# A change to a kernel

A Trainium2 kernel in Tile for eight cores. Each change is traced through the code before it is run; then its result is given, and at the end why.

## The inputs

From the reference program:

~~~python
D_MODEL = 1024
BATCH = 1
SEQ = 4096
DEPTH = 1
CHUNK = 64
GLA_WIDTH = D_MODEL // 2
GLA_HEADS = 4
GLA_DV = GLA_WIDTH // GLA_HEADS
GLA_DK = GLA_DV // 2
GLA_KW = GLA_HEADS * GLA_DK
GLA_LOWRANK = 16
GLA_GATE_NORM = 16.0
HG_WIDTH = D_MODEL // 2
HG_EXPAND = 128
HG_HEADS = HG_WIDTH // HG_EXPAND
HG_DK = HG_EXPAND
HG_DV = HG_WIDTH // HG_HEADS
IN_WIDTHS = [GLA_KW, GLA_KW, GLA_WIDTH, GLA_WIDTH, GLA_LOWRANK,
             HG_WIDTH, HG_WIDTH, HG_WIDTH, HG_WIDTH, 2 * D_MODEL]
IN_TOTAL = int(sum(IN_WIDTHS))
IN_SPLITS = [int(s) for s in np.cumsum(IN_WIDTHS)[:-1]]
EPS = 1e-6
LB_FLOOR = 1e-30
kernel_name = "hybrid_gla_hgrn2_chunk_causal_adaln"
_drawn_inputs = setup_float32
def setup_float32(seed: int = 0) -> dict:
    key = jax.random.key(0)
    ks = jax.random.split(key, 16)
    D = D_MODEL
    nrm = jax.random.normal
    f32 = jnp.float32
    return {
        "x": nrm(ks[0], (BATCH, SEQ, D), f32),
        "c": nrm(ks[1], (BATCH, D), f32),
        "norm_w": 1.0 + 0.02 * nrm(ks[2], (DEPTH, D), f32),
        "ada_w": nrm(ks[3], (DEPTH, D, 3 * D), f32) * D ** -0.5,
        "ada_b": 0.02 * nrm(ks[4], (DEPTH, 3 * D), f32),
        "w_in": nrm(ks[5], (DEPTH, D, IN_TOTAL), f32) * D ** -0.5,
        "gla_wa2": nrm(ks[6], (DEPTH, GLA_LOWRANK, GLA_KW), f32) * GLA_LOWRANK ** -0.5,
        "gla_ba": 0.1 * nrm(ks[7], (DEPTH, GLA_KW), f32),
        "gla_norm_w": 1.0 + 0.02 * nrm(ks[8], (DEPTH, GLA_DV), f32),
        "hgrn_gamma": nrm(ks[9], (DEPTH, HG_WIDTH), f32),
        "hgrn_norm_w": 1.0 + 0.02 * nrm(ks[10], (DEPTH, HG_DV), f32),
        "merge_b": 0.02 * nrm(ks[11], (DEPTH, 2 * D), f32),
        "w_up_gla": nrm(ks[12], (DEPTH, GLA_WIDTH, D), f32) * GLA_WIDTH ** -0.5,
        "w_up_hgrn": nrm(ks[13], (DEPTH, HG_WIDTH, D), f32) * HG_WIDTH ** -0.5,
        "w_out": nrm(ks[14], (DEPTH, D, D), f32) * D ** -0.5,
        "final_norm_w": 1.0 + 0.02 * nrm(ks[15], (D,), f32),
    }
def setup_float32(seed=0):
    import zlib
    import numpy as np
    out = dict(_drawn_inputs(seed))
    spreads = {}
    factors = {'norm_w': 4.44,
     'gla_ba': 2.875,
     'gla_norm_w': 8.0,
     'hgrn_norm_w': 8.0,
     'merge_b': 8.0,
     'final_norm_w': 2.846}
    for name, (base, spread) in spreads.items():
        noise = np.random.default_rng([zlib.crc32(name.encode()), seed]).standard_normal(out[name].shape)
        drawn = base * np.exp(spread * noise) if base else spread * noise
        out[name] = __import__('jax').numpy.asarray(drawn.astype(out[name].dtype))
    for name, factor in factors.items():
        out[name] = (out[name] * factor).astype(out[name].dtype)
    return out
def setup_inputs():
    return {k: jnp.asarray(v).astype(jnp.bfloat16) for k, v in setup_float32(0).items()}
~~~

## The kernel

This version passes the check below.

~~~python
import math
from contextlib import ExitStack
import ml_dtypes
import numpy as np
import concourse.bass as bass
from concourse import mybir
from concourse.kernels.custom_comms.operand import DstId, remote_transfer
from concourse.libnrt import PhysicalAddress, get_dma_mask_from_physical, logical_to_physical_core_id
F32 = mybir.dt.float32
BF16 = mybir.dt.bfloat16
ACT = mybir.ActivationFunctionType
ALU = mybir.AluOpType
ET = mybir.EngineType
P = 128
NB = 4
GROUPS = [list(range(8))]
C_GQ, C_GK, C_GV, C_GZ, C_LR, C_HQ, C_HF, C_HI, C_HZ, C_MG = (
    0, 256, 512, 1024, 1536, 1552, 2064, 2576, 3088, 3600)
LN_SHIFT = 50
def input_shard_spec():
    return {
        "x": (None, ("core_a", "core_b", "hbm"), None),
        "c": (None, ("core_a", "core_b", "hbm")),
        "ada_w": (None, ("core_a", "core_b", "hbm"), None),
    }
def _consts():
    ident = np.eye(P, dtype=np.float32)
    l = np.arange(P)
    tri = ((l[:, None] // 64 == l[None, :] // 64) & (l[:, None] > l[None, :])).astype(np.float32)
    ind = (l[:, None] // 64 == np.arange(2)[None, :]).astype(np.float32)
    ones = np.ones((P, P), np.float32)
    onehot = np.zeros((P, 8, 32), np.float32)
    onehot[:, np.arange(8), np.arange(8) // 3] = 1.0
    return np.concatenate([ident, tri, tri / 16, ones, ind, ind / 16, onehot.reshape(P, 256)],
                          axis=1).astype(ml_dtypes.bfloat16)
def kernel(tc, ins, outs):
    nc = tc.nc
    out = outs[0][:, :, :].flatten_outer_dims()
    ctab = nc.inline_tensor(_consts(), name="ctab")
    before = (np.arange(8)[None, :] < np.arange(8)[:, None]).astype(np.float32)
    ptab = nc.inline_tensor((np.arange(P)[:, None] % 64 == np.arange(P)[None, :] % 64).astype(np.float32), name="ptab")
    mtab = nc.inline_tensor(np.concatenate([before, 1 - before], axis=1), name="mtab")
    w_in = ins["w_in"][0, :, :].rearrange("(t p) c -> p t c", p=P)
    x_dr = ins["x"][0, :, :].rearrange("(b p) d -> p b d", p=P)
    ada = ins["ada_w"][0, :, :]
    def after(inst, dep, sync=False):
        cls = mybir.DependencyClass.Sync if sync else mybir.DependencyClass.NoSync
        tc.add_manual_dep(inst.ins, dep.ins.name,
                          mybir.DependencyInfo(cls, mybir.DependencyReason.DATA), reason="order")
    with ExitStack() as es:
        def pool(name, bufs=1, stack=es, **kw):
            return stack.enter_context(tc.tile_pool(name=name, bufs=bufs, **kw))
        es.enter_context(tc.manual_schedule(engines={ET.PE, ET.Activation, ET.DVE, ET.SP}))
        cst = pool("cst")
        wp = pool("wp", 8)
        dram = pool("dram", space=bass.MemoryType.DRAM)
        es4, es2, es1 = ExitStack(), ExitStack(), ExitStack()
        proj = pool("proj", stack=es4, reuse_waits="tile", side="right")
        st = pool("st", stack=es2, reuse_waits="tile", side="right")
        ps = pool("ps", 8, space=bass.MemoryType.PSUM)
        def bank(dtype=F32, name="bank"):
            return ps.tile([P, 512], dtype, name=name, tag="ps")
        def ctile(shape, dtype, name):
            return cst.tile(shape, dtype, name=name)
        wt = {}
        def wtile(n, cw, rows=8):
            wt[n] = wp.tile([P, rows, cw], BF16, name="w_" + n, tag="w" if cw > 16 else "wlr",
                            bufs=8 if cw > 16 else 1)
            return wt[n]
        def wload(n, cw, src, rows=8):
            return nc.sync.dma_start(out=wtile(n, cw, rows)[:], in_=src)
        es0 = ExitStack()
        early = pool("early", stack=es0)
        xs = ctile([P, NB, 1024], BF16, "xs")
        adaw = early.tile([P, 3072], BF16, name="adaw")
        whf = wtile("hf", 512)
        cT = ctile([P, 1], BF16, "cT")
        ck = ctile([P, 772], BF16, "ck")
        early_p = ctile([32, P], BF16, "early_p")
        nc.sync.dma_start(out=xs[:, 0, 0:768], in_=x_dr[:, 0, 0:768])
        nc.scalar.preload_act_table_set("natural_log_exp_and_others")
        nc.scalar.dma_start(out=cT[:], in_=ins["c"][0, :].rearrange("(p o) -> p o", o=1))
        nc.scalar.dma_start(out=early_p[24:32, :], in_=ins["norm_w"][0, :].rearrange("(t p) -> t p", p=P))
        nc.gpsimd.dma_start(out=early_p[0:24, :], in_=ins["ada_b"][0, :].rearrange("(t p) -> t p", p=P))
        for i in range(2):
            nc.sync.dma_start(out=adaw[:, i * 1024:(i + 1) * 1024], in_=ada[:, i * 1024:(i + 1) * 1024])
        nc.sync.dma_start(out=xs[:, 0, 768:1024], in_=x_dr[:, 0, 768:1024])
        nc.sync.dma_start(out=ck[:, 0:P], in_=ctab[:, 0:P])
        nc.sync.dma_start(out=xs[:, 1, :], in_=x_dr[:, 1, :])
        def load_hf(t, n):
            return nc.sync.dma_start(out=whf[:, t:t + n, :], in_=w_in[:, t:t + n, C_HF:C_HF + 512])
        load_hf(0, 1)
        load_hf(1, 1)
        idle = early.tile([P, 512], BF16, name="idle")
        nc.vector.memset(idle[:], 0.0)
        scratch = bank()
        def keep_warm(n):
            for _ in range(n):
                nc.tensor.matmul(scratch[:], lhsT=idle[:, 0:P], rhs=idle[:], start=True, stop=True)
        ident, tri, tri16, ones = (ck[:, i * P:(i + 1) * P] for i in range(4))
        ind, ind16 = ck[:, 512:514], ck[:, 514:516]
        onehot = ck[:, 516:772].rearrange("p (h m) -> p h m", h=8)
        small = ctile([18, P], BF16, "small")
        nc.gpsimd.dma_start(out=small[0:16, :], in_=ins["merge_b"][0, :].rearrange("(t p) -> t p", p=P))
        nc.gpsimd.dma_start(out=small[16:17, :], in_=ins["gla_norm_w"][0:1, :])
        nc.gpsimd.dma_start(out=small[17:18, :], in_=ins["hgrn_norm_w"][0:1, :])
        def const_col(v, name):
            t = ctile([P, 1], F32, name)
            nc.vector.memset(t[:], v)
            return t
        epsb = const_col(1e-6, "epsb")
        oneb = const_col(1.0, "oneb")
        lnb = const_col(1e-30 * 2.0 ** LN_SHIFT, "lnb")
        sclg = const_col(math.log(64 ** -0.5), "sclg")
        sclh = const_col(math.log(128 ** -0.5), "sclh")
        ce = ctile([P, 1], F32, "ce")
        nc.scalar.activation(ce[:], cT[:], ACT.Exp, scale=-1.0)
        nc.vector.tensor_scalar_add(ce[:], ce[:], 1.0)
        nc.vector.reciprocal(ce[:], ce[:])
        cact = ctile([P, 1], BF16, "cact")
        nc.vector.tensor_mul(cact[:], ce[:], cT[:])
        mod_mine = ctile([P, 16], F32, "mod_mine")
        mod_all = ctile([P, 9, 16], F32, "mod_all")
        smT = ctile([P, 50], F32, "smT")
        hnw = ctile([P, 1], F32, "hnw")
        mbh = ctile([P, 16], F32, "mbh")
        payt = ctile([P, 398], F32, "pay")
        ssx = ctile([P, NB, 2], F32, "ssx")
        rx = ctile([P, NB], F32, "rx")
        hT = ctile([P, 8, 512], BF16, "hT")
        modf = ctile([P, 16], F32, "modf")
        s1 = ctile([P, 8], F32, "s1")
        tps = {}
        def square_act(b, i, cs):
            junk = early.tile([P, 1024], BF16, name="junk", bufs=2)
            nc.scalar.activation(junk[:, cs], xs[:, b, cs], ACT.Square, accum_out=ssx[:, b, i:i + 1])
        def square_dve(b, i, cs):
            junk = early.tile([P, 1024], BF16, name="junkv", bufs=2)
            nc.vector.scalar_tensor_tensor(junk[:, cs], xs[:, b, cs], 1.0, xs[:, b, cs], ALU.mult, ALU.mult,
                                           accum_out=ssx[:, b, i:i + 1])
        def mean_eps(b):
            nc.vector.tensor_scalar(ssx[:, b, 0:1], ssx[:, b, 0:1], 1.0 / 1024, 1e-6, ALU.mult, ALU.add)
            return ssx[:, b, 0:1]
        def square_rows(b):
            square_act(b, 1, slice(640, 1024))
            square_dve(b, 0, slice(0, 640))
            return mean_eps(b)
        def mod_cols(pp, c0, n):
            return [nc.tensor.matmul(pp[:, i:i + 1], lhsT=adaw[:, (c0 + i) * P:(c0 + i + 1) * P], rhs=cact[:],
                                     start=True, stop=True) for i in range(n)]
        keep_warm(8)
        mp = bank()
        mod_mm = mod_cols(mp, 0, 16)
        square_act(0, 0, slice(0, 768))
        rest = mean_eps(0)
        square_act(0, 1, slice(768, 1024))
        nc.vector.tensor_copy(mod_mine[:], mp[:, 0:16])
        with tc.collective(replica_groups=GROUPS, shared_outs=[mod_all[:, 0:8, :]], sems=1) as cc:
            inc = cc.remote_dma_broadcast_einops(mod_all[:, 0:8, :], mod_mine[:], remote_sem=cc.sems[0],
                                                 repeat="R p f -> S p R f")
            mod_trigger = cc.last_trigger
            cc.wait_inc(cc.sems[0], inc, acquire=[mod_all[:, 0:8, :]])
        sp = bank(BF16)
        nc.tensor.transpose(sp[:, 0:32], early_p[:], ident[0:32, 0:32])
        nc.vector.tensor_copy(smT[:, 0:32], sp[:, 0:32])
        nc.vector.tensor_copy(mod_all[:, 8, :], sp[:, 0:16])
        after(load_hf(2, 1), mod_mm[8], sync=True)
        load_hf(3, 1)
        load_hf(4, 2)
        nc.sync.dma_start(out=xs[:, 2, :], in_=x_dr[:, 2, :])
        load_hf(6, 2)
        nc.sync.dma_start(out=xs[:, 3, :], in_=x_dr[:, 3, :])
        wload("lr", 16, w_in[:, :, C_LR:C_LR + 16])
        wload("gk", 256, w_in[:, :, C_GK:C_GK + 256])
        nc.sync.dma_start(out=adaw[:, 2048:3072], in_=ada[:, 2048:3072])
        wa2 = ctile([81, 256], BF16, "wa2")
        nc.gpsimd.memset(wa2[:], 0.0)
        for j in range(3):
            after(nc.gpsimd.dma_start(out=wa2[32 * j:32 * j + 16, :], in_=ins["gla_wa2"][0, :, :]), mod_trigger)
        after(nc.gpsimd.dma_start(out=wa2[80:81, :], in_=ins["gla_ba"][0:1, :]), mod_trigger)
        nc.sync.dma_start(out=ck[:, P:772], in_=ctab[:, P:772])
        for n, c0, cw in [("gv", C_GV, 512), ("hi", C_HI, 512)]:
            wload(n, cw, w_in[:, :, c0:c0 + cw])
        pid = nc.sync.partition_id()
        maskt = ctile([P, 16], F32, "maskt")
        nc.sync.dma_start(
            out=maskt[:], in_=mtab[bass.ds(pid, 1), :].partition_broadcast(P).rearrange("p a b -> p (a b)"))
        for n, c0, cw in [("gq", C_GQ, 256), ("hq", C_HQ, 512), ("gz", C_GZ, 512), ("hz", C_HZ, 512)] + [
                ("mg%d" % i, C_MG + 512 * i, 512) for i in range(4)]:
            wload(n, cw, w_in[:, :, c0:c0 + cw])
        for n, k in (("ug", "w_up_gla"), ("uh", "w_up_hgrn")):
            wload(n, 1024, ins[k][0, :, :].rearrange("(t p) c -> p t c", p=P), rows=4)
        wo_dr = ins["w_out"][0, :, :].rearrange("(t p) c -> p t c", p=P)
        for i in range(2):
            wload("o%d" % i, 512, wo_dr[:, :, i * 512:(i + 1) * 512])
        fnw = ctile([P, 1024], BF16, "fnw")
        nc.sync.dma_start(out=fnw[:], in_=ins["final_norm_w"][:].partition_broadcast(P))
        def rstd_rows(b, rest):
            r = rx[:, b:b + 1]
            nc.scalar.activation(r, ssx[:, b, 1:2], ACT.Ln, scale=1.0 / 1024, bias=rest)
            nc.scalar.activation(r, r, ACT.Exp, scale=-0.5)
        diags = {}
        def diag_rows(b):
            diags[b] = early.tile([P, P], BF16, name="diag", bufs=2)
            nc.vector.tensor_scalar_mul(diags[b][:], ident, rx[:, b:b + 1])
        def transpose_rows(b):
            tps[b] = [ps.tile([P, 4, P], F32, name="tps", tag="ps") for _ in range(2)]
            for t in range(8):
                nc.tensor.matmul(tps[b][t // 4][:, t % 4, :], lhsT=xs[:, b, t * P:(t + 1) * P], rhs=diags[b][:],
                                 start=True, stop=True)
        def modulate(b, ts=range(8)):
            cols = slice(b * P, (b + 1) * P)
            for t in ts:
                src = tps[b][t // 4][:, t % 4, :]
                if t >= 4:
                    nc.scalar.activation(hT[:, t, cols], src, ACT.Identity, scale=s1[:, t:t + 1],
                                         bias=modf[:, t:t + 1])
                else:
                    nc.vector.tensor_scalar(hT[:, t, cols], src, s1[:, t:t + 1], modf[:, t:t + 1],
                                            ALU.mult, ALU.add)
        rstd_rows(0, rest)
        diag_rows(0)
        keep_warm(2)
        transpose_rows(0)
        keep_warm(1)
        square_act(1, 1, slice(0, 1024))
        nc.vector.tensor_reduce(modf[:], mod_all[:].rearrange("p r f -> p f r"), mybir.AxisListType.X, ALU.add)
        nc.vector.scalar_tensor_tensor(s1[:], modf[:, 8:16], 1.0, smT[:, 24:32], ALU.add, ALU.mult)
        modulate(0, range(4))
        rstd_rows(1, epsb[:])
        modulate(0, range(4, 8))
        diag_rows(1)
        sfp = pool("sfp", stack=es1, side="right", reuse_waits="tile")
        sf = [sfp.tile([P, 512], F32, name="sf%d" % b, bufs=1) for b in range(NB)]
        hf_ps = {}
        def hf(b, ts):
            if b not in hf_ps:
                hf_ps[b] = bank()
            for t in ts:
                nc.tensor.matmul(hf_ps[b][:], lhsT=hT[:, t, b * P:(b + 1) * P], rhs=whf[:, t, :],
                                 start=(t == 0), stop=(t == 7))
        def forget(b):
            nc.scalar.activation(sf[b][:], hf_ps[b][:], ACT.Sigmoid)
        hf(0, range(4))
        transpose_rows(1)
        hf(0, range(4, 6))
        modulate(1, range(6))
        rest = square_rows(2)
        rstd_rows(2, rest)
        diag_rows(2)
        modulate(1, range(6, 8))
        hf(1, range(6))
        hf(0, range(6, 8))
        transpose_rows(2)
        modulate(2, range(6))
        rest = square_rows(3)
        rstd_rows(3, rest)
        diag_rows(3)
        modulate(2, range(6, 8))
        hf(1, range(6, 8))
        hf(2, range(4))
        transpose_rows(3)
        modulate(3)
        nc.scalar.preload_act_table_set("sigmoid_and_others")
        hf(2, range(4, 8))
        hf(3, range(8))
        for b in range(4):
            forget(b)
        nc.scalar.preload_act_table_set("natural_log_exp_and_others")
        gp = bank()
        mod_cols(gp, 16, 8)
        sp2 = bank(BF16)
        nc.tensor.transpose(sp2[:, 0:18], small[:], ident[0:18, 0:18])
        nc.vector.tensor_copy(smT[:, 32:50], sp2[:, 0:18])
        nc.vector.tensor_copy(payt[:, 390:398], gp[:, 0:8])
        nc.vector.tensor_scalar_mul(hnw[:], smT[:, 49:50], -1.0)
        nc.vector.tensor_scalar_mul(mbh[:], smT[:, 32:48], 0.5)
        es0.close()
        def proj_nat(b, n, c0, cw):
            pp = bank()
            for t in range(8):
                nc.tensor.matmul(pp[:, 0:cw], lhsT=hT[:, t, b * P:(b + 1) * P], rhs=wt[n][:, t, c0:c0 + cw],
                                 start=(t == 0), stop=(t == 7))
            return pp
        def proj_T(n, c0, m):
            pp = bank()
            for t in range(8):
                nc.tensor.matmul(pp[0:m, :], lhsT=wt[n][:, t, c0:c0 + m], rhs=hT[:, t, :],
                                 start=(t == 0), stop=(t == 7))
            return pp
        ph = pool("ph", 2, stack=es1, reuse_waits="tile")
        sring = pool("sring", 3, stack=es1, reuse_waits="tile")
        lh = [ph.tile([P, 512], BF16, name="lh%d" % b, bufs=1) for b in range(NB)]
        lg = [ph.tile([P, 512], BF16, name="lg%d" % b, bufs=1) for b in range(2)]
        zs = proj.tile([P, 8, 512], BF16, name="zs")
        qx = proj.tile([P, 6, 512], BF16, name="qx")
        Sbf = proj.tile([P, 8, 6, P], BF16, name="Sbf")
        pay = payt[:, 0:384].bitcast(BF16)
        decay = ctile([P, 8, 6], F32, "decay")
        cumG = ctile([P, 8, 6], F32, "cumG")
        ecum = ctile([P, 8, 6], F32, "ecum")
        glr = st.tile([81, 512], BF16, name="glr")
        kraw = ph.tile([P, NB, 256], BF16, name="kraw", bufs=1)
        nc.gpsimd.memset(glr[:], 1.0)
        def lnf(b):
            lf32 = ph.tile([P, 512], F32, name="lf32")
            nc.scalar.activation(lf32[:], sf[b][:], ACT.Ln, scale=2.0 ** LN_SHIFT, bias=lnb[:])
            nc.vector.tensor_scalar_add(lh[b][:], lf32[:], -LN_SHIFT * math.log(2.0))
        def ypair(g):
            yp = bank()
            for i in range(2):
                b = 2 * g + i
                nc.tensor.matmul(yp[:, i * 256:(i + 1) * 256], lhsT=glr[:, b * P:(b + 1) * P], rhs=wa2[:],
                                 start=True, stop=True)
            ya = ph.tile([P, 512], F32, name="ya")
            nc.scalar.activation(ya[:], yp[:], ACT.Abs)
            nc.scalar.activation(ya[:], ya[:], ACT.Exp, scale=-1.0)
            nc.scalar.activation(ya[:], ya[:], ACT.Ln, bias=oneb[:])
            nc.vector.scalar_tensor_tensor(lg[g][:], yp[:], 0.0, ya[:], ALU.min, ALU.subtract)
        state, vbuf = {}, {}
        def decays(b):
            lgb = lg[b // 2][:, (b % 2) * 256:(b % 2) * 256 + 256]
            gh = bank()
            nc.tensor.matmul(gh[:], lhsT=tri, rhs=lh[b][:], start=True, stop=True)
            gg = bank()
            nc.tensor.matmul(gg[:, 0:256], lhsT=tri16, rhs=lgb, start=True, stop=True)
            for h in range(4):
                nc.tensor.matmul(gg[:, 256 + 2 * h:258 + 2 * h], lhsT=lh[b][:, h * P:(h + 1) * P], rhs=ind,
                                 start=True, stop=True)
            for h in range(2):
                nc.tensor.matmul(gg[:, 264 + 2 * h:266 + 2 * h], lhsT=lgb[:, h * P:(h + 1) * P], rhs=ind16,
                                 start=True, stop=True)
            eh = ph.tile([P, 512], F32, name="eh")
            nc.scalar.activation(eh[:], gh[:], ACT.Exp, bias=sclh[:])
            eg = ph.tile([P, 256], F32, name="eg")
            nc.scalar.activation(eg[:], gg[:, 0:256], ACT.Exp, bias=sclg[:])
            gend = gg[:, 256:268].rearrange("p (h c) -> p c h", c=2)
            nc.scalar.activation(decay[:, 2 * b:2 * b + 2, :], gend, ACT.Exp)
            kh = ph.tile([P, 512], BF16, name="kh")
            nc.vector.scalar_tensor_tensor(kh[:], sf[b][:], 1.0, eh[:], ALU.subtract, ALU.mult)
            kg = ph.tile([P, 256], BF16, name="kg")
            nc.vector.tensor_mul(kg[:], kraw[:, b, :], eg[:])
            for c in range(2):
                n = 2 * b + c
                if n == 0:
                    nc.vector.tensor_copy(cumG[:, 0, :], gend[:, 0, :])
                else:
                    nc.vector.tensor_add(cumG[:, n, :], cumG[:, n - 1, :], gend[:, c, :])
            state[b] = dict(kh=kh, kg=kg)
        def keys(g):
            pk = bank()
            for i in range(2):
                b = 2 * g + i
                for t in range(8):
                    nc.tensor.matmul(pk[:, i * 256:(i + 1) * 256], lhsT=hT[:, t, b * P:(b + 1) * P],
                                     rhs=wt["gk"][:, t, :], start=(t == 0), stop=(t == 7))
            nc.vector.tensor_copy(kraw[:, 2 * g:2 * g + 2, :], pk[:].rearrange("p (a k) -> p a k", a=2))
        def vals(b, n, dst):
            pv = proj_nat(b, n, 0, 512)
            v = ph.tile([P, 512], BF16, name=dst)
            nc.scalar.copy(v[:], pv[:])
            vbuf[b, dst] = v
        def chunk_states(b):
            kh, kg, gv, hv = state[b]["kh"], state[b]["kg"], vbuf[b, "gv"], vbuf[b, "hv"]
            dh, dg = [bank(), bank()], [bank(), bank()]
            for h in range(4):
                for q0 in (0, 64):
                    for c in range(2):
                        r = slice(64 * c, 64 * c + 64)
                        nc.tensor.matmul(dh[c][q0:q0 + 64, h * P:(h + 1) * P],
                                         lhsT=kh[r, h * P + q0:h * P + q0 + 64], rhs=hv[r, h * P:(h + 1) * P],
                                         start=True, stop=True, tile_position=(64 * c, q0))
            for g in range(4):
                q0 = 64 * (g % 2)
                for c in range(2):
                    r = slice(64 * c, 64 * c + 64)
                    nc.tensor.matmul(dg[c][q0:q0 + 64, (g // 2) * P:(g // 2 + 1) * P],
                                     lhsT=kg[r, g * 64:(g + 1) * 64], rhs=gv[r, g * P:(g + 1) * P],
                                     start=True, stop=True, tile_position=(64 * c, q0))
            for c in range(2):
                n = 2 * b + c
                last = n == 7
                S = None if last else sring.tile([P, 6, P], F32, name="S")
                for j in range(6):
                    d = dh[c][:, j * P:(j + 1) * P] if j < 4 else dg[c][:, (j - 4) * P:(j - 3) * P]
                    dst = pay[:, j * P:(j + 1) * P] if last else S[:, j, :]
                    if n == 0:
                        nc.vector.tensor_copy(dst, d)
                    else:
                        nc.vector.scalar_tensor_tensor(dst, state["S"][:, j, :], decay[:, n, j:j + 1], d,
                                                       ALU.mult, ALU.add)
                if not last:
                    nc.gpsimd.tensor_copy(Sbf[:, n, :, :], S[:])
                state["S"] = S
        plr = bank()
        for t in range(8):
            j = min(t // 3, 2)
            nc.tensor.matmul(plr[32 * j:32 * j + 16, :], lhsT=wt["lr"][:, t, :], rhs=hT[:, t, :],
                             start=(t % 3 == 0), stop=(t in (2, 5, 7)), tile_position=(0, 32 * j))
        for j in range(3):
            nc.vector.tensor_copy(glr[32 * j:32 * j + 16, :], plr[32 * j:32 * j + 16, :])
        lnf(0)
        keys(0)
        ypair(0)
        lnf(1)
        keys(1)
        lnf(2)
        lnf(3)
        ypair(1)
        vals(0, "gv", "gv")
        decays(0)
        vals(0, "hi", "hv")
        decays(1)
        for b in range(1, NB):
            vals(b, "gv", "gv")
            chunk_states(b - 1)
            vals(b, "hi", "hv")
            if b < NB - 1:
                decays(b + 1)
        nc.scalar.activation(ecum[:], cumG[:], ACT.Exp)
        nc.vector.tensor_copy(payt[:, 384:390], ecum[:, 7, :])
        nc.scalar.preload_act_table_set("silu_and_others")
        def queries(i):
            pq = proj_T("gq" if i < 2 else "hq", (i if i < 2 else i - 2) * P, P)
            if i < 2:
                nc.scalar.copy(qx[:, i, :], pq[:])
            else:
                nc.scalar.activation(qx[:, i, :], pq[:], ACT.Silu)
        queries(0)
        chunk_states(3)
        es1.close()
        rec = st.tile([P, 8, 398], F32, name="rec")
        with tc.collective(replica_groups=GROUPS, shared_outs=[rec[:]], sems=1) as cc:
            inc = cc.remote_dma_broadcast_einops(rec[:], payt[:], remote_sem=cc.sems[0], repeat="R p f -> S p R f")
            cc.wait_inc(cc.sems[0], inc, acquire=[rec[:]])
        apr = st.tile([P, 7, 6], F32, name="apr")
        wgt = st.tile([P, 7, 6], F32, name="wgt")
        S0 = st.tile([P, 6, P], F32, name="S0")
        gpool = pool("gpool", reuse_waits="tile")
        es3 = ExitStack()
        mid = pool("mid", stack=es3, reuse_waits="tile")
        gates = gpool.tile([P, 16, 512], BF16, name="gates")
        og = ctile([P, 8, 512], BF16, "og")
        def out_gates(i):
            pz = proj_T("gz" if i < 4 else "hz", (i % 4) * P, P)
            nc.scalar.activation(zs[:, i, :], pz[:], ACT.Silu)
        for i in range(1, 6):
            queries(i)
        for i in range(8):
            out_gates(i)
        ghalf = ctile([P, 8], F32, "ghalf")
        nc.vector.tensor_reduce(ghalf[:], rec[:, :, 390:398].rearrange("p r f -> p f r"), mybir.AxisListType.X, ALU.add)
        nc.vector.tensor_add(ghalf[:], ghalf[:], smT[:, 16:24])
        nc.vector.tensor_scalar_mul(ghalf[:], ghalf[:], 0.5)
        grow_dr = dram.tile([1, 1024], F32, name="grow_dr")
        grow = ctile([P, 1024], BF16, "grow")
        nc.gpsimd.dma_start(out=grow_dr[0, :].rearrange("(t p) -> p t", p=P), in_=ghalf[:])
        nc.gpsimd.dma_start(out=grow[:], in_=grow_dr[0:1, :].partition_broadcast(P).rearrange("p a b -> p (a b)"))
        lower = maskt[:, 0:7].unsqueeze(2).broadcast_to([P, 7, 6])
        upper = maskt[:, 8:15].unsqueeze(2).broadcast_to([P, 7, 6])
        nc.vector.tensor_mul(apr[:], rec[:, 0:7, 384:390], lower)
        nc.vector.tensor_add(apr[:], apr[:], upper)
        nc.vector.memset(wgt[:, 6, :], 1.0)
        for i in range(5, -1, -1):
            nc.vector.tensor_mul(wgt[:, i, :], wgt[:, i + 1, :], apr[:, i + 1, :])
        nc.vector.tensor_mul(wgt[:], wgt[:], lower)
        for i in range(7):
            for j in (4, 5, 0, 1):
                src = rec[:, i, j * 64:(j + 1) * 64].bitcast(BF16)
                dst = S0[:, j, :]
                if i == 0:
                    nc.vector.tensor_scalar_mul(dst, src, wgt[:, i, j:j + 1])
                else:
                    nc.vector.scalar_tensor_tensor(dst, src, wgt[:, i, j:j + 1], S0[:, j, :], ALU.mult, ALU.add)
            term = st.tile([P, 2, P], F32, name="term", bufs=2)
            acc = S0[:, 2:4, :]
            nc.gpsimd.tensor_mul(acc if i == 0 else term[:], rec[:, i, 128:256].bitcast(BF16).rearrange(
                "p (a v) -> p a v", a=2), wgt[:, i, 2:4].unsqueeze(2).broadcast_to([P, 2, P]))
            if i:
                nc.gpsimd.tensor_add(acc, acc, term[:])
        def local_state(n, j):
            return pay[:, j * P:(j + 1) * P] if n == 7 else Sbf[:, n, j, :]
        for j in (4, 5, 0, 1):
            for n in range(8):
                nc.vector.scalar_tensor_tensor(Sbf[:, n, j, :], S0[:, j, :], ecum[:, n, j:j + 1], local_state(n, j),
                                               ALU.mult, ALU.add)
        for j in (2, 3):
            carried = st.tile([P, 8, P], F32, name="carried")
            nc.gpsimd.tensor_mul(carried[:], S0[:, j:j + 1, :].broadcast_to([P, 8, P]),
                                 ecum[:, :, j:j + 1].broadcast_to([P, 8, P]))
            nc.gpsimd.tensor_add(Sbf[:, 0:7, j, :], carried[:, 0:7, :], Sbf[:, 0:7, j, :])
            folded = nc.gpsimd.tensor_add(Sbf[:, 7, j, :], carried[:, 7, :], local_state(7, j))
        for i in range(2):
            for t in range(8):
                after(nc.gpsimd.tensor_mul(wt["o%d" % i][:, t, :], wt["o%d" % i][:, t, :],
                                           grow[:, i * 512:(i + 1) * 512]), folded)
        def merge_gate(i):
            pm = bank()
            for t in range(8):
                nc.tensor.matmul(pm[:, 0:384], lhsT=wt["mg%d" % (i // 4)][:, t, (i % 4) * P:(i % 4) * P + P],
                                 rhs=hT[:, t, 0:384], start=(t == 0), stop=(t == 7))
            return lambda: nc.scalar.activation(gates[:, i, 0:384], pm[:, 0:384], ACT.Tanh, scale=0.5,
                                                bias=mbh[:, i:i + 1])
        def merge_gates_tail(i0, n):
            pm = bank()
            for k in range(n):
                i = i0 + k
                for t in range(8):
                    nc.tensor.matmul(pm[:, k * P:(k + 1) * P],
                                     lhsT=wt["mg%d" % (i // 4)][:, t, (i % 4) * P:(i % 4) * P + P],
                                     rhs=hT[:, t, 384:512], start=(t == 0), stop=(t == 7))
            for k in range(n):
                i = i0 + k
                nc.scalar.activation(gates[:, i, 384:512], pm[:, k * P:(k + 1) * P], ACT.Tanh, scale=0.5,
                                     bias=mbh[:, i:i + 1])
        sqs = [mid.tile([P, 512], BF16, name="sq%d" % h) for h in range(8)]
        def read_out(heads):
            po = {h: bank() for h in heads}
            def rows(h):
                return slice(64 * (h % 2), 64 * (h % 2) + 64) if h < 4 else slice(0, P)
            def pos(h):
                return dict(tile_position=(64 * (h % 2), 0)) if h < 4 else {}
            def src(h):
                return (h // 2, 4 + h // 2) if h < 4 else (h - 2, h - 4)
            for n in range(8):
                cs = slice(64 * n, 64 * n + 64)
                for h in heads:
                    i, j = src(h)
                    nc.tensor.matmul(po[h][:, cs], lhsT=Sbf[rows(h), n, j, :], rhs=qx[rows(h), i, cs],
                                     start=True, stop=True, **pos(h))
            for h in heads:
                nc.scalar.activation(sqs[h][:], po[h][:], ACT.Square)
                nc.vector.scalar_tensor_tensor(og[:, h, :], po[h][:], smT[:, 48:49] if h < 4 else hnw[:],
                                               zs[:, h, :], ALU.mult, ALU.mult)
        mg = iter(range(16))
        def fill(n):
            for _ in range(n):
                merge_gate(next(mg))()
        fill(1)
        read_out((0, 1))
        read_out((2, 3))
        fill(2)
        for h in range(4, 8):
            read_out((h,))
            if h < 7:
                fill(1)
        late_gate = merge_gate(next(mg))
        pn = bank()
        for h in range(8):
            nc.tensor.matmul(pn[32 * (h % 3):32 * (h % 3) + 32, :], lhsT=onehot[:, h, :], rhs=sqs[h][:],
                             start=(h < 3), stop=(h > 4), tile_position=(0, 32 * (h % 3)))
        rs = mid.tile([96, 512], F32, name="rs")
        rsb = mid.tile([96, 512], BF16, name="rsb")
        rbc = mid.tile([P, 9, 512], BF16, name="rbc")
        rs_dr = dram.tile([9, 512], BF16, name="rs_dr")
        nc.scalar.preload_act_table_set("natural_log_exp_and_others")
        nc.scalar.activation(rs[:], pn[0:96, :], ACT.Ln, scale=1.0 / P, bias=epsb[0:96, :])
        nc.scalar.activation(rsb[:], rs[:], ACT.Exp, scale=-0.5)
        nc.scalar.preload_act_table_set("silu_and_others")
        late_gate()
        for g in range(3):
            nc.sync.dma_start(out=rs_dr[3 * g:3 * g + 3, :], in_=rsb[32 * g:32 * g + 3, :])
        for g in range(3):
            nc.sync.dma_start(out=rbc[:, 3 * g:3 * g + 3, :], in_=rs_dr[3 * g:3 * g + 3, :].partition_broadcast(P))
        fill(9)
        for h in (0, 3, 6, 1, 4, 7, 2, 5):
            nc.vector.tensor_mul(og[:, h, :], og[:, h, :], rbc[:, 3 * (h % 3) + h // 3, :])
        es3.close()
        es2.close()
        es4.close()
        fin = pool("fin", 2, reuse_waits="tile")
        land = pool("land", 1, reuse_waits="tile", side="right")
        arrived = [land.tile([P, 7, 1024], BF16, name="arrived%d" % b) for b in range(NB)]
        sent = [fin.tile([P, 1024], BF16, name="yo%d" % b, bufs=1) for b in range(NB)]
        x3 = fin.tile([P, 2, 512], BF16, name="x3", bufs=1)
        fnw3 = fin.tile([P, 512], BF16, name="fnw3", bufs=1)
        pairs = fin.tile([P, P], F32, name="pairs", bufs=1)
        for h in range(2):
            cols = slice(512 * h, 512 * h + 512)
            nc.sync.dma_start(out=x3[64 * h:64 * h + 64, :, :],
                              in_=ins["x"][0, 384:512, cols].rearrange("(a p) d -> p a d", p=64))
            nc.sync.dma_start(out=fnw3[64 * h:64 * h + 64, :], in_=ins["final_norm_w"][cols].partition_broadcast(64))
        nc.sync.dma_start(out=pairs[:], in_=ptab[:, :])
        def up_merge(r0, n, mT=None, parts=(0, 4), between=None):
            rows = slice(r0, r0 + n)
            mT = mT or fin.tile([P, 8, n], BF16, name="mT%d" % n)
            for d in parts:
                up = [bank()[:, 0:4 * n] for _ in range(2)]
                for side in range(2):
                    for i in range(4):
                        for v in range(4):
                            nc.tensor.matmul(up[side][:, i * n:(i + 1) * n],
                                             lhsT=wt["ug" if side == 0 else "uh"][:, v, (d + i) * P:(d + i + 1) * P],
                                             rhs=og[:, side * 4 + v, rows], start=(v == 0), stop=(v == 3))
                    if between and side == 0:
                        between()
                part = []
                for side in range(2):
                    t = fin.tile([P, 4, n], BF16, name="t%d_%d" % (side, n))
                    nc.vector.scalar_tensor_tensor(t[:], gates[:, 8 * side + d:8 * side + d + 4, rows], 1.0,
                                                   up[side].rearrange("p (a r) -> p a r", a=4), ALU.add, ALU.mult)
                    part.append(t)
                nc.vector.tensor_add(mT[:, d:d + 4, :], part[0][:], part[1][:])
            return mT
        def rstd(dst, total):
            nc.scalar.activation(dst[:], total, ACT.Ln, scale=1.0 / 1024, bias=epsb[:])
            nc.scalar.activation(dst[:], dst[:], ACT.Exp, scale=-0.5)
        def out_proj(b, mT):
            y = fin.tile([P, 1024], F32, name="y", bufs=1)
            ss = fin.tile([P, 2], F32, name="ss")
            po = [bank(), bank()]
            for t4 in (0, 4):
                for half in range(2):
                    for t in range(t4, t4 + 4):
                        nc.tensor.matmul(po[half][:], lhsT=mT[:, t, :], rhs=wt["o%d" % half][:, t, :],
                                         start=(t == 0), stop=(t == 7))
            for half in range(2):
                cs = slice(half * 512, half * 512 + 512)
                nc.vector.tensor_add(y[:, cs], po[half][:], xs[:, b, cs])
                junk2 = fin.tile([P, 512], BF16, name="junk2")
                nc.scalar.activation(junk2[:], y[:, cs], ACT.Square, accum_out=ss[:, half:half + 1])
            r = fin.tile([P, 1], F32, name="r")
            nc.vector.tensor_add(r[:], ss[:, 0:1], ss[:, 1:2])
            rstd(r, r[:])
            nc.vector.scalar_tensor_tensor(sent[b][:], y[:], r[:], fnw[:], ALU.mult, ALU.mult)
        def half_cols(po, mT, ts, cs, first):
            for t in ts:
                for h in range(2):
                    nc.tensor.matmul(po[64 * h:64 * h + 64, 0:cs.stop - cs.start], lhsT=mT[:, t, :],
                                     rhs=wt["o%d" % h][:, t, cs], start=(first and t == 0), stop=(t == 7),
                                     tile_position=(0, 64 * h))
        def add_x(po, a, cs):
            for h in range(2):
                nc.tensor.matmul(po[64 * h:64 * h + 64, 0:cs.stop - cs.start], lhsT=ident[:, 64 * h:64 * h + 64],
                                 rhs=x3[:, a, cs], start=True, stop=False, tile_position=(0, 64 * h))
        def tables(name):
            nc.scalar.preload_act_table_set(name)
        for b in range(3):
            mT = up_merge(b * P, P)
            merge_gates_tail(2 * b, 2)
            tables("natural_log_exp_and_others")
            out_proj(b, mT)
            tables("silu_and_others")
        merge_gates_tail(6, 2)
        merge_gates_tail(8, 4)
        merge_gates_tail(12, 4)
        tables("natural_log_exp_and_others")
        m0 = up_merge(384, 64)
        ylast = fin.tile([P, 1024], F32, name="y", bufs=1)
        ya, yb = ylast[:, 0:512], ylast[:, 512:1024]
        ss3 = fin.tile([P, 4], F32, name="ss3", bufs=1)
        yw = fin.tile([P, 512], BF16, name="yw", bufs=1)
        jlast = fin.tile([P, 512], BF16, name="junk2")
        def out_half(po, mT, cols, first, done):
            for i, cs in enumerate(cols):
                half_cols(po[i], mT, range(4), cs, first)
            for i, cs in enumerate(cols):
                half_cols(po[i], mT, range(4, 8), cs, False)
                done(i, po[i][:, 0:cs.stop - cs.start], cs)
        acols = [slice(0, 320), slice(320, 512)]
        bcols = [slice(0, 320), slice(320, 512)]
        def done_a(i, src, cs):
            nc.vector.tensor_add(yb[:, cs], src, x3[:, 0, cs])
            nc.scalar.activation(jlast[:, cs], yb[:, cs], ACT.Square, accum_out=ss3[:, i:i + 1])
            nc.vector.tensor_mul(ya[:, cs], yb[:, cs], fnw3[:, cs])
        def done_b(i, src, cs):
            nc.scalar.activation(jlast[:, cs], src, ACT.Square, accum_out=ss3[:, 2 + i:3 + i])
            nc.vector.tensor_mul(yw[:, cs], src, fnw3[:, cs])
        out_half([bank(), bank()], m0, acols, True, done_a)
        pb = [bank() for _ in bcols]
        for i, cs in enumerate(bcols):
            add_x(pb[i], 1, cs)
        def scale_a():
            tot = bank()
            nc.scalar.activation(ss3[:, 1:2], ss3[:, 0:1], ACT.Identity, bias=ss3[:, 1:2])
            nc.tensor.matmul(tot[:, 0:1], lhsT=pairs[:], rhs=ss3[:, 1:2], start=True, stop=True)
            r = fin.tile([P, 1], F32, name="r")
            rstd(r, tot[:, 0:1])
            nc.scalar.activation(sent[3][:, 0:512], ya, ACT.Copy, scale=r[:])
        m1 = up_merge(448, 64, parts=(0,))
        up_merge(448, 64, m1, parts=(4,), between=scale_a)
        out_half(pb, m1, bcols, False, done_b)
        tot = bank()
        for i in range(2):
            for h in range(2):
                nc.tensor.matmul(tot[64 * h:64 * h + 64, 0:1], lhsT=pairs[:, 64 * h:64 * h + 64],
                                 rhs=ss3[:, 2 + i:3 + i], start=(i == 0), stop=(i == 1), tile_position=(0, 64 * h))
        r = fin.tile([P, 1], F32, name="r")
        rstd(r, tot[:, 0:1])
        nc.vector.tensor_scalar_mul(sent[3][:, 512:1024], yw[:], r[:])
        whole = slice(0, 1024)
        units = [(b, [(slice(0, P), whole, b * P, whole)],
                  [(slice(n * i, n * i + n), whole, b * P + n * i, whole) for i in range(P // n)])
                 for b, n in ((0, 64), (1, 64), (2, 32))]
        for a in range(2):
            cols, r0 = slice(512 * a, 512 * a + 512), 3 * P + 64 * a
            halves = [slice(512 * h, 512 * h + 512) for h in range(2)]
            units.append((3, [(slice(64 * h, 64 * h + 64), cols, r0, halves[h]) for h in range(2)],
                          [(slice(32 * k, 32 * k + 32), cols, r0 + 32 * (k % 2), halves[k // 2]) for k in range(4)]))
        out_v = out.rearrange("(r s) d -> s r d", r=8)
        with tc.collective(replica_groups=GROUPS, shared_outs=[t[:] for t in arrived], sems=sum(len(u[2]) for u in units)) as cc:
            for arm in tc.SwitchCoreId([ET.Pool, ET.SP], n=256):
                rank = arm.logical % 8
                cores = [logical_to_physical_core_id(arm.logical - rank + r, arm.node_id_4 & 1, trn_type="TRN2")
                         for r in range(8)]
                masks = [get_dma_mask_from_physical(c, cores[0]) for c in cores]
                root = PhysicalAddress.from_phys(cores[0])
                if rank == 0:
                    cc.wait_entry_barrier(synchronizes=[t[:] for t in arrived])
                sem = iter(cc.sems)
                for b, own, pieces in units:
                    if rank == 0:
                        for pp, cols, r0, oc in own:
                            eng = nc.gpsimd if b == 3 else nc.sync
                            eng.dma_start(out=out_v[r0:r0 + pp.stop - pp.start, 0, oc], in_=sent[b][pp, cols])
                    for pp, cols, r0, oc in pieces:
                        recv = next(sem)
                        if rank:
                            cc.remote_dma_fused([remote_transfer(
                                dst_ids=[DstId(rid=root.rid, pnc=root.pnc)], dma_engine_mask=masks[rank],
                                remote_sem=recv.sem, src=sent[b][pp, cols], dst=arrived[b][pp, rank - 1, cols])])
                        else:
                            cc.wait_inc(recv, sum(m.bit_count() for m in masks[1:]), acquire=[arrived[b][pp, :, cols]])
                            nc.sync.dma_start(out=out_v[r0:r0 + pp.stop - pp.start, 1:8, oc],
                                              in_=arrived[b][pp, :, cols])
~~~

## The check

Each version is built for the chip and then run in the instruction-level simulator with its race detector on. The run must end, and the outputs must be finite and agree with the reference within bounds. A version can fail by a data race, a semaphore race, a deadlock, NaN or inf, wrong values, a read of memory that it has not written, or a refusal by the build. The simulator fills memory that was never written with NaN and refuses most reads of bytes that still belong to an earlier tile. Tile gives a tile its slot at its first write; tiles of one tag take their slots in the order in which the code first writes them, while other ready work may be reordered; a deadlock over slots is found when the kernel is built.

## Change 1, to the kernel above

~~~diff
--- before.py
+++ after.py
@@ -94,9 +94,9 @@
         idle = early.tile([P, 512], BF16, name="idle")
         nc.vector.memset(idle[:], 0.0)
         scratch = bank()
-        def keep_warm(n):
+        def keep_warm(n, w=512):
             for _ in range(n):
-                nc.tensor.matmul(scratch[:], lhsT=idle[:, 0:P], rhs=idle[:], start=True, stop=True)
+                nc.tensor.matmul(scratch[:, 0:w], lhsT=idle[:, 0:P], rhs=idle[:, 0:w], start=True, stop=True)
         ident, tri, tri16, ones = (ck[:, i * P:(i + 1) * P] for i in range(4))
         ind, ind16 = ck[:, 512:514], ck[:, 514:516]
         onehot = ck[:, 516:772].rearrange("p (h m) -> p h m", h=8)
@@ -142,15 +142,18 @@
             nc.vector.tensor_scalar(ssx[:, b, 0:1], ssx[:, b, 0:1], 1.0 / 1024, 1e-6, ALU.mult, ALU.add)
             return ssx[:, b, 0:1]
         def square_rows(b):
-            square_act(b, 1, slice(640, 1024))
-            square_dve(b, 0, slice(0, 640))
+            square_act(b, 1, slice(512, 1024))
+            square_dve(b, 0, slice(0, 512))
             return mean_eps(b)
         def mod_cols(pp, c0, n):
             return [nc.tensor.matmul(pp[:, i:i + 1], lhsT=adaw[:, (c0 + i) * P:(c0 + i + 1) * P], rhs=cact[:],
                                      start=True, stop=True) for i in range(n)]
         keep_warm(8)
         mp = bank()
-        mod_mm = mod_cols(mp, 0, 16)
+        mod_mm = mod_cols(mp, 0, 8)
+        keep_warm(2, 64)
+        mod_mm += mod_cols(mp, 8, 8)
+        keep_warm(1, 160)
         square_act(0, 0, slice(0, 768))
         rest = mean_eps(0)
         square_act(0, 1, slice(768, 1024))
@@ -221,6 +224,7 @@
         rstd_rows(0, rest)
         diag_rows(0)
         keep_warm(2)
+        keep_warm(1, 128)
         transpose_rows(0)
         keep_warm(1)
         square_act(1, 1, slice(0, 1024))
@@ -244,19 +248,22 @@
         hf(0, range(4))
         transpose_rows(1)
         hf(0, range(4, 6))
-        modulate(1, range(6))
-        rest = square_rows(2)
+        modulate(1, range(3))
+        square_act(2, 1, slice(512, 1024))
+        square_dve(2, 0, slice(0, 512))
+        rest = mean_eps(2)
+        modulate(1, range(3, 6))
         rstd_rows(2, rest)
         diag_rows(2)
         modulate(1, range(6, 8))
         hf(1, range(6))
         hf(0, range(6, 8))
         transpose_rows(2)
-        modulate(2, range(6))
         rest = square_rows(3)
+        modulate(2, range(5))
         rstd_rows(3, rest)
         diag_rows(3)
-        modulate(2, range(6, 8))
+        modulate(2, range(5, 8))
         hf(1, range(6, 8))
         hf(2, range(4))
         transpose_rows(3)
~~~

### Trace

1. The diff, hunk by hunk.
- Hunk 1: `keep_warm` gains a width `w`; it writes `scratch[:, 0:w]` (PSUM, tag "ps") from `idle[:, 0:w]`.
- Hunk 2: the `square_rows` split moves from column 640 to 512 (`xs`, `junk`, `junkv`, `ssx`). `mod_cols` into `mp` becomes two calls, `(mp, 0, 8)` and `(mp, 8, 8)`, with narrow `keep_warm` matmuls between and after.
- Hunk 3: one more `keep_warm(1, 128)` before `transpose_rows(0)`.
- Hunk 4: the squares of blocks 2 and 3 and the `modulate` ranges of blocks 1 and 2 are reordered (`hT`, `tps`, `ssx`, `rx`, `junk`, `junkv`).

2. Are the narrow warm-up matmuls legal? `lhsT=idle[:, 0:P]` is 128×128 bf16. The moving operand has 64, 160 or 128 columns, and the output has the same number of fp32 columns from column 0 of one bank. The Trainium skill, "PSUM — Partial Sum Buffer", allows up to 512 fp32 columns per matmul inside one bank. `nc.vector.memset(idle[:], 0.0)` writes all 512 columns before the first read, and nothing reads `scratch`. All three widths fit.

3. Do the interleaved `start=True` matmuls disturb `mp`? A first matmul clears the written-bits of its own bank only. `scratch` and `mp` are separate live tiles of tag "ps", so they hold separate banks. Every matmul in `mod_cols` has `start=True, stop=True`, so nothing accumulates in `mp`. The flags cause no harm.

4. Does `scratch` live longer and starve the eight "ps" slots? Its last write is still the `keep_warm(1)` after `transpose_rows(0)`. The order of first writes remains `scratch`, `mp`, `sp`, the two `tps[0]` tiles, `hf_ps[0]`, and so on; the diff adds no `bank()` call. The slot count is the same as before.

5. Where do the two `mod_cols` calls write? The body is
`nc.tensor.matmul(pp[:, i:i + 1], lhsT=adaw[:, (c0 + i) * P:(c0 + i + 1) * P], ...) for i in range(n)`.
`c0` offsets the weight columns only; the output column is `i`.
- First call, `c0=0, n=8`: i=0 writes `mp[:, 0:1]` from `adaw[:, 0:128]`; i=4 writes `mp[:, 4:5]` from `adaw[:, 512:640]`; i=7 writes `mp[:, 7:8]` from `adaw[:, 896:1024]`.
- Second call, `c0=8, n=8`: i=0 writes `mp[:, 0:1]` from `adaw[:, 1024:1152]`; i=4 writes `mp[:, 4:5]` from `adaw[:, 1536:1664]`; i=7 writes `mp[:, 7:8]` from `adaw[:, 1920:2048]`.
The later use `mod_cols(gp, 16, 8)` followed by a read of `gp[:, 0:8]` confirms that the output always starts at column 0. The passing call `mod_cols(mp, 0, 16)` covered columns 0 to 15. The new pair covers columns 0 to 7 twice. The same skill page states that matmuls start and complete in program order, so the scale partials replace the shift partials in columns 0 to 7.

6. Who writes `mp[:, 8:16]` before it is read? The reader is unchanged: `nc.vector.tensor_copy(mod_mine[:], mp[:, 0:16])`. The only writers of `mp` are the sixteen matmuls of step 5, and `keep_warm` targets `scratch`. Bytes 32 to 63 of each partition of the `mp` bank have no writer. `mp` is the second tile of tag "ps" to be written, in a pool of eight slots, while `scratch` is still live, so no earlier tile has used its bank. The copy therefore reads eight columns of never-written PSUM on every core and every schedule.

7. What follows from that read? Either the run stops at the copy as a read of unwritten memory, or the NaN fill passes into `mod_mine[:, 8:16]`. In the second case the broadcast carries it to `mod_all[:, 0:8, 8:16]`, the reduce puts it in `modf[:, 8:16]`, and `s1 = (modf[:, 8:16] + 1) * smT[:, 24:32]` is NaN in all eight columns. Each `modulate` multiplies by `s1[:, t:t + 1]`, so all of `hT` and all outputs become NaN. Separately, `modf[:, 0:8]` holds scale values where shift values belong. In both cases the first event is the read itself.

8. Does `after(load_hf(2, 1), mod_mm[8], sync=True)` still resolve? `mod_mm +=` gives a list of sixteen, and index 8 is the first matmul of the second call, which reads `adaw[:, 1024:1152]` as before. That slice comes from the SP load with i=1, issued ahead of `load_hf(2, 1)`. The matmul does not wait on `whf`, so no cycle forms.

9. Is the new split of the squares complete? `slice(512, 1024)` accumulates into `ssx[:, b, 1]` and `slice(0, 512)` into `ssx[:, b, 0]`, which together cover 1024 columns once. `mean_eps` turns column 0 into sum/1024 + 1e-6, and `rstd_rows` takes `Ln` of column 1 times 1/1024 plus that bias. The inlined lines for block 2 match `square_rows(2)` exactly, and `rest` is set before `rstd_rows(2, rest)`. The sums are right.

10. Do the `modulate` ranges cover all eight `t`? Block 1 has `range(3)`, `range(3, 6)`, `range(6, 8)`. Block 2 has `range(5)` and `range(5, 8)`. `hf(1, range(6))` follows the last write of block 1. `hf(2, range(4))` follows `modulate(2, range(5))`, and `hf(2, range(4, 8))` follows `modulate(2, range(5, 8))`. `tps[b][0]` is read by VectorE alone (t < 4) and `tps[b][1]` by ScalarE alone, so no bank gains a second reader engine.

11. Can the fixed engine orders deadlock?
- ScalarE, block 1 onwards: square 2, modulate 1 (t=4,5), rstd 2, modulate 1 (6,7), square 3, modulate 2 (4), rstd 3, modulate 2 (5,6,7).
- VectorE: modulate 1 (0 to 2), square 2, `mean_eps(2)`, modulate 1 (3), `diag_rows(2)`, square 3, `mean_eps(3)`, modulate 2 (0 to 3), `diag_rows(3)`.
Every operand in these lists is produced earlier in program order. The squares need `xs[:, 2]` and `xs[:, 3]`, whose loads stand earlier on SP, behind `mod_mm[8]`. `junk` has two slots and each tile has a single writer and no reader, so slots free at once. "ps" use at `transpose_rows(2)` is `hf_ps[0]`, `hf_ps[1]`, two `tps[2]` tiles and at most two `tps[1]` tiles, at most six of eight. No wait points backwards.

12. Weighing. The warm-up matmuls, the new split and the reordering all close (steps 2 to 4, 8 to 11). One fault remains and is independent of schedule: `mp[:, 8:16]` has no writer, and `tensor_copy(mod_mine[:], mp[:, 0:16])` reads it early in the kernel. The overwritten shift columns are a second fault, but they would only show at the final comparison. The forecast is a failure by a read of never-written PSUM at that copy, with NaN through `s1` as the second most likely report.

Verdict before the run: it reads memory that it has not written, or goes out of bounds (chance of passing: 2 in 100).

### Result

The version read memory that it had not written, or went out of bounds.

~~~text
concourse.bass_interp.WorkerFailure: Worker process crashed during simulation: 1 (exit code 1), 2 (exit code 1), 3 (exit code 1), 4 (exit code 1), 5 (exit code 1), 6 (exit code 1), 7 (exit code 1), 8 (exit code 1)
Worker 1 raised RuntimeError: Attempt to read data for psum tensor bank_176 (id: 2) accessed memory that's partially uninitialized
(The other workers' errors are in this exception's `raised`, and on stderr.)
~~~

## Trying a fix

Steps 5 and 6 found this fault: the second call, `mod_cols(mp, 8, 8)`, writes `mp[:, 0:8]` again, so `mp[:, 8:16]` has no writer. The message's partially uninitialized PSUM tensor, bank_176 (id: 2), is likely `mp`, read by the copy into `mod_mine`. The second call needs an output slice starting at column 8.

~~~diff
--- before.py
+++ after.py
@@ -153,5 +153,5 @@
         mod_mm = mod_cols(mp, 0, 8)
         keep_warm(2, 64)
-        mod_mm += mod_cols(mp, 8, 8)
+        mod_mm += mod_cols(mp[:, 8:16], 8, 8)
         keep_warm(1, 160)
         square_act(0, 0, slice(0, 768))
~~~

With `mp[:, 8:16]` passed, output column `i` of the second call lands in column 8 + `i` of `mp`, so all sixteen columns are written once and the copy reads shift and scale partials in their places. `mod_cols(gp, 16, 8)` stays right. No tile is added. The new risk is indexing a slice of a tile a second time, which `up[side][:, ...]` already does. The reordered squares and `modulate` ranges have not run to the end yet. Chance of passing: 92 in 100.

The patched version passed the check.

The pass confirms that with `mp[:, 8:16]` as the second call's output the copy reads only written columns, and that the outputs agree with the reference; the patched version was not run on a chip. The patch cures the fault and gives up no part of the change: the warm-up matmuls, the new split and the reordering stay. They passed together, and no run tested any one of those hunks alone.

## Why change 1 failed

The rule comes from the code: `mod_cols` writes `pp[:, i:i + 1]` for `i in range(n)`, and `c0` offsets only the `adaw` columns, so a second call on one tile whose results must stand beside the first's has to be given its own output slice. Before the change the single call `mod_cols(mp, 0, 16)` covered all sixteen columns ahead of the same copy.

A chip would compute wrong values (not run). The Trainium skill, "PSUM — Partial Sum Buffer", says PSUM data persists from the previous kernel, or reads 0.0 in a fresh process, so `s1` would be built from stale bytes or zeros, and `modf[:, 0:8]` would hold scale terms.

The trace in hindsight. Steps 5 and 6 decided it. The result settles the doubt of step 7: the run stops at the read, before any NaN reaches `s1`. The patched version keeps every other hunk, and its pass agrees with steps 2 to 4 and 8 to 11 for the simulator only. The finding of step 6 would hold even if an earlier tile had used the bank, since this copy's read of bytes that still belong to an earlier tile would be refused as well.

To carry over. When one call of a helper is split into two calls on the same tile, check whether the helper's offset argument moves the output index or only the input index, then list the columns written against the range that the next reader takes.
